# A change to a kernel

A Trainium2 kernel in raw Bass. Each change is traced through the code before it is run; then its result is given, and at the end why.

## The inputs

From the reference program:

~~~python
D_MODEL = 2048
BATCH = 1
SEQ = 256
DEPTH = 2
MIX = D_MODEL
HALF = MIX // 2
HEAD_DIM = 128
N_HEADS = HALF // HEAD_DIM
POOL_WINDOWS = (2, 4, 8, 16)
POOL_GROUPS = len(POOL_WINDOWS)
POOL_GW = HALF // POOL_GROUPS
MOBA_BLOCK = 256
MOBA_TOPK = 3
MOBA_Q_CHUNK = 64
DSA_TOPK_MAX = 256
DSA_IDX_HEADS = 8
DSA_IDX_DIM = 64
DSA_Q_CHUNK = 128
CONV_WIDTH = 31
N_EVEN = (DEPTH + 1) // 2
N_ODD = DEPTH // 2
EVEN_WIDTHS = (HALF, HALF, HALF, HALF, MIX)
EVEN_IN = 4 * HALF + MIX
ODD_WIDTHS = (HALF, HALF, HALF, DSA_IDX_HEADS * DSA_IDX_DIM, DSA_IDX_HEADS, DSA_IDX_DIM, HALF, HALF, MIX)
ODD_IN = 5 * HALF + DSA_IDX_HEADS * DSA_IDX_DIM + DSA_IDX_HEADS + DSA_IDX_DIM + MIX
EPS = 1e-6
NEG_INF = -1e30
kernel_name = 'hybrid_pool_moba_dsa_conformer_trunk'
_drawn_inputs = setup_inputs
def setup_inputs(seed: int = 0) -> dict:
    key = jax.random.key(seed)
    ks = jax.random.split(key, 18)
    f32 = jnp.float32
    def nrm(k, shape, s):
        return jax.random.normal(k, shape, f32) * s
    return {
        'x': nrm(ks[0], (BATCH, SEQ, D_MODEL), 1.0),
        'c': nrm(ks[1], (BATCH, D_MODEL), 1.0),
        'norm_g': 1.0 + nrm(ks[2], (DEPTH, D_MODEL), 0.02),
        'ada_w': nrm(ks[3], (DEPTH, D_MODEL, 3 * D_MODEL), 0.5 * D_MODEL ** -0.5),
        'ada_b': nrm(ks[4], (DEPTH, 3 * D_MODEL), 0.02),
        'w_out': nrm(ks[5], (DEPTH, MIX, D_MODEL), MIX ** -0.5),
        'ev_w_in': nrm(ks[6], (N_EVEN, D_MODEL, EVEN_IN), D_MODEL ** -0.5),
        'pool_w': nrm(ks[7], (N_EVEN, POOL_GROUPS, POOL_GW, POOL_GW), POOL_GW ** -0.5),
        'pool_scale': 1.0 + nrm(ks[8], (N_EVEN, HALF), 0.1),
        'moba_qn': 1.0 + nrm(ks[9], (N_EVEN, HEAD_DIM), 0.02),
        'moba_kn': 1.0 + nrm(ks[10], (N_EVEN, HEAD_DIM), 0.02),
        'od_w_in': nrm(ks[11], (N_ODD, D_MODEL, ODD_IN), D_MODEL ** -0.5),
        'dsa_qn': 1.0 + nrm(ks[12], (N_ODD, HEAD_DIM), 0.02),
        'dsa_kn': 1.0 + nrm(ks[13], (N_ODD, HEAD_DIM), 0.02),
        'conv_w': nrm(ks[14], (N_ODD, CONV_WIDTH, HALF), CONV_WIDTH ** -0.5),
        'conv_b': nrm(ks[15], (N_ODD, HALF), 0.02),
        'conv_ln_g': 1.0 + nrm(ks[16], (N_ODD, HALF), 0.02),
        'conv_ln_b': nrm(ks[17], (N_ODD, HALF), 0.02),
    }
def setup_inputs(seed=0):
    import zlib
    import numpy as np
    out = dict(_drawn_inputs(seed))
    spreads = {}
    factors = {'norm_g': 5.089,
     'ada_b': 2.986,
     'pool_scale': 3.602,
     'moba_qn': 8.0,
     'moba_kn': 8.0,
     'dsa_qn': 8.0,
     'dsa_kn': 8.0,
     'conv_b': 8.0,
     'conv_ln_g': 8.0,
     'conv_ln_b': 8.0}
    for name, (base, spread) in spreads.items():
        noise = np.random.default_rng([zlib.crc32(name.encode()), seed]).standard_normal(out[name].shape)
        drawn = base * np.exp(spread * noise) if base else spread * noise
        out[name] = __import__('jax').numpy.asarray(drawn.astype(out[name].dtype))
    for name, factor in factors.items():
        out[name] = (out[name] * factor).astype(out[name].dtype)
    return out
~~~

## The kernel

This version passes the check below. Parts that the changes do not touch are left out, as marked.

~~~python
from contextlib import ExitStack
import concourse.bass as bass
from concourse import mybir
F32 = mybir.dt.float32
F32R = mybir.dt.float32r
ALU = mybir.AluOpType
ACT = mybir.ActivationFunctionType
AX_X = mybir.AxisListType.X
P = 128
D_MODEL = 2048
SEQ = 256
HALF = D_MODEL // 2
KC = D_MODEL // P
HC = HALF // P
QT = SEQ // P
# ... lines 16 to 24 left out
U0, Q0, V0, G0, O0 = 0, 8, 24, 32, 48
AB1, QI1, KW1, Q1, V1, G1, O1 = 64, 80, 84, 85, 101, 109, 125
N_SLABS = 141
AHEAD = 2
K0, K1 = Q0 + 8, Q1 + 8
# ... lines 30 to 32 left out
FIRST = 4 * UNITS
# ... lines 34 to 39 left out
WIDE = (12, 8)
UNSPLIT = WIDE[0]
# ... lines 42 to 60 left out
def conv_plan():
    ops = [(2 * m + s, k) for m in range(HC // 2) for k in range(CONV_WIDTH) for s in range(2)]
    plan, n = {}, 0
    for w0, w1, taps in ((72, 86, 7), (86, 94, 8), (94, 98, 3), (98, 101, 8), (101, 102, 4), (102, 104, 7),
                         (104, 106, 4), (106, 110, 6)):
        for w in range(w0, w1):
            plan[w] = ops[n:n + taps]
            assert all(w > max(AB1 + 2 * j + 1, AB1 + WIDE[1] - 1) for j, _ in plan[w])
# ... lines 69 to 71 left out
def build(nc, xT, params, pool_w, w_slabs, ada_units, x1_dram, outT):
    ctx = ExitStack()
    with ctx:
        def sb(name, shape, dt=F32):
            return ctx.enter_context(nc.sbuf_tensor(name, shape, dt))
        def sem(name):
            return ctx.enter_context(nc.semaphore(name))
# ... lines 79 to 87 left out
        X = sb("X", [P, KC, SEQ])
        V = sb("V", [P, QT, HALF])
        Y = sb("Y", [P, HC, SEQ])
        U = sb("U", [P, HC, PAD + SEQ])
        T = sb("T", [P, 2, SEQ])
        SG = sb("SG", [P, 2, SEQ])
        SP = sb("SP", [P, 2, KEYS])
        PTs = sb("PTs", [P, 2, KEYS])
        KD = sb("KD", [P, QT, P])
# ... lines 97 to 100 left out
        ones = sb("ones", [P, P])
# ... lines 102 to 110 left out
        st = sb("st", [P, 5, 2 * KC])
        rr = sb("rr", [P, 2 * KC])
        nm = sb("nm", [P, 2, QT])
        ls = sb("ls", [P, 2, QT])
        rl = sb("rl", [P, 2, QT])
        m8 = sb("m8", [P, QT, 8])
        wi = sb("wi", [P, QT, IDX_HEADS])
        lnh = sb("lnh", [P, 2 * HC])
# ... lines 119 to 124 stand in the diff
        VX = V[:].rearrange("p a (b t) -> p (a b) t", t=SEQ)
        KT = X[:, HC:2 * HC, :].rearrange("p a t -> p (a t)").rearrange("p (q n) -> p q n", q=QT)
        PW = V[:].rearrange("p a (b c) -> p (a b) c", c=512).rearrange("p g (k n) -> p g k n", k=2)
        poolA, poolB = (t[:].rearrange("p a b -> p (a b)")[:, 0:2 * (SEQ + 16)].rearrange("p (c t) -> p c t", c=2)
                        for t in (SP, PTs))
        par_in, x_in, pw_in = sem("par_in"), sem("x_in"), sem("pw_in")
        raw_in = [sem(f"raw_in{i}") for i in range(4)]
        y_in = [sem(f"y_in{i}") for i in range(2)]
# ... lines 133 to 136 left out
        z_free = [sem(f"z_free{i}") for i in range(2)]
# ... lines 138 to 150 left out
        root_done = sem("root_done")
        diag_ready = sem("diag_ready")
        spread = sem("spread")
        rr_ready = sem("rr_ready")
        r_copied = sem("r_copied")
        q_read = sem("q_read")
        s_read = sem("s_read")
        xr_done = sem("xr_done")
# ... lines 159 to 165 stand in the diff
        gain_ready = sem("gain_ready")
        xr_in = [sem(f"xr_in{i}") for i in range(4)]
        store = [sem(f"store{i}") for i in range(4)]
        last_store = sem("last_store")
        d_ready, pool_mm, pool_out = sem("d_ready"), sem("pool_mm"), sem("pool_out")
        kdiag, kb_done, kmul = sem("kdiag"), sem("kb_done"), sem("kmul")
        ds_ready, scored, s_added, max_done = sem("ds_ready"), sem("scored"), sem("s_added"), sem("max_done")
        exp_done, p_scaled, pt_done, pt_copied = sem("exp_done"), sem("p_scaled"), sem("pt_done"), sem("pt_copied")
# ... lines 174 to 183 left out
        def run(eng, w0, w1, step):
            with eng.Fori(0, (w1 - w0) // 2) as t:
                step(w0, t)
                step(w0 + 1, t)
            if (w1 - w0) % 2:
                step(w1 - 1, None)
        def now(w, t):
            return w if t is None else w + 2 * t
        def unit_slot(n):
            return n % 8 if n < FIRST else n % 4
        def unit_uses(n, t):
            uses = n // 8 + 1 if n < FIRST else FIRST // 8 + (n - FIRST) // 4 + 1
            return uses if t is None else uses + t
# ... lines 197 to 208 left out
        def x_written(eng, layer, count):
            last = (O0, O1)[layer] + count - 1
            for w in (last - 1, last):
                eng.wait_ge(z_free[w % 2], w // 2 + 2)
# ... lines 213 to 216 left out
        def bank_uses(w, t):
            return w // 2 if t is None else w // 2 + t
# ... lines 219 to 225 left out
        def load_slab(eng, w, t):
            for half in range(2):
# ... lines 228 to 231 left out
                elif w > UNSPLIT:
                    eng.wait_ge(lo_done, 2 * now(w, t) + half + 1)
# ... lines 234 to 237 left out
                k0 = K0 if w < V0 else K1
                if k0 <= w < k0 + HC:
                    second = (w - k0) % 2
                    k = 8 * second + 4 * half
                    eng.dma_start(raw[:, slot].rearrange("p (a k) n -> p a (k n)", a=2),
                                  w_slabs[bass.ds(now(w - second, t), 2), :, k:k + 4, :]
                                  .rearrange("a p k n -> p a (k n)")).then_inc(raw_in[slot], 16)
                    continue
                eng.dma_start(raw[:, slot], w_slabs[bass.ds(now(w, t), 1), :, 8 * half:8 * half + 8, :]
                              .rearrange("a p k n -> p (a k) n")).then_inc(raw_in[slot], 16)
        @block.sync
        def _(sp):
# ... lines 250 to 252 left out
            def load_units(n, count, t):
                for u in range(count):
# ... lines 255 to 259 left out
                    sp.dma_start(unit_at(n + u), ada_units[bass.ds(unit, 1)].rearrange("a p n -> p (a n)"))\
# ... lines 261 to 282 left out
            def step(w, t):
                load_slab(sp, w + AHEAD, t)
                load_units(*units_at(w), t)
            for w0, w1 in ((13, 14), (14, 22), (22, 34), (34, 48), (48, 62), (62, 72),
                           (72, 91), (91, 99), (99, 110), (110, 125), (125, 131),
                           (131, 132), (132, N_SLABS - AHEAD)):
                if w0 in (13, 34, 62, 110, 131):
                    for w in range(w0, w1):
                        step(w, None)
                else:
                    run(sp, w0, w1, step)
            for j in range(KC - 4, KC):
                w = O1 + j
                sp.wait_ge(z_free[w % 2], w // 2 + 2)
# ... lines 297 to 299 left out
        def _(pool):
            n = [0]
            def own(ins):
                n[0] += 1
                ins.then_inc(pool_self, 1)
                pool.wait_ge(pool_self, n[0])
# ... lines 306 to 308 left out
            pool.memset(ones[:], 1.0).then_inc(const, 1)
            own(pool.memset(ident[:], 0.0))
            pool.affine_select(out=ident[:], in_=ident[:], compare_op=ALU.not_equal, fill=1.0, base=0,
                               pattern=[[-1, P]], channel_multiplier=1).then_inc(const, 1)
            pool.memset(U[:, :, 0:PAD], 0.0).then_inc(const, 1)
            pool.iota(rc[:], pattern=[[1, 16]], base=1, channel_multiplier=0,
                      allow_small_or_imprecise_dtypes=True).then_inc(const, 1)
            for c0, c1, q0 in ((0, P, 0), (P, KEYS, P)):
                own(pool.iota(D[:, c0:c1], pattern=[[1, c1 - c0]], base=-q0, channel_multiplier=-1,
                              allow_small_or_imprecise_dtypes=True))
                own(pool.affine_select(out=D[:, c0:c1], in_=D[:, c0:c1], compare_op=ALU.is_ge, fill=-BIG,
                                       base=q0, pattern=[[-1, c1 - c0]], channel_multiplier=1))
# ... lines 321 to 326 stand in the diff
                    a = HC * layer + h
                    if a >= 2:
                        pool.wait_ge(s_added, a - 1)
                    pool.tensor_scalar(DS[:, a % 2, :], mask[:], 2.0 ** -(h + 1), None, ALU.mult)\
                        .then_inc(ds_ready, 1)
            def load_x(layer, m):
                src = xT if layer == 0 else x1_dram
                if m >= 2:
                    pool.wait_ge(pv_done, HC * (layer + 1))
# ... lines 336 to 342 left out
                pool.dma_start(out, src[:, 4 * m:4 * m + 4, :]).then_inc(xr_in[m], 16)
            def add_square(j):
                pool.wait_ge(sq_done, KC + j + 1)
                if j == 0:
                    own(pool.tensor_copy(squares, T[:, 0, :]))
                else:
                    own(pool.tensor_tensor(squares, squares, T[:, j % 2, :], ALU.add))
                pool.sem_inc(stat_done, 1)
            def store_x(layer, m):
                x_written(pool, layer, 4 * (m + 1))
                pool.dma_start((x1_dram if layer == 0 else outT)[:, 4 * m:4 * m + 4, :],
                               X[:, 4 * m:4 * m + 4, :]).then_inc(store[m], 16)
            clear(2)
            clear(3)
# ... lines 357 to 362 stand in the diff
            slopes(0, range(0, 2))
            clear(7)
            slopes(0, range(2, HC))
            load_x(0, 2)
            load_x(0, 3)
            own(pool.memset(PTs[:, 0, :], 0.0))
            for c0, c1, q0 in ((0, P, 0), (P, KEYS, P)):
                pool.affine_select(out=PTs[:, 0, c0:c1], in_=PTs[:, 0, c0:c1], compare_op=ALU.is_ge,
                                   fill=NEG_INF, base=q0, pattern=[[-1, c1 - c0]],
# ... lines 372 to 375 left out
            add_square(1)
            clear(9)
            for m in range(3):
                for j in range(4 * m + 2, 4 * m + 6):
                    add_square(j)
                store_x(0, m)
            clear(10)
            store_x(0, 3)
# ... lines 384 to 389 stand in the diff
                pool.wait_ge(store[m], 16)
            load_x(1, 2)
            load_x(1, 3)
            load_x(1, 0)
            load_x(1, 1)
            for m in range(3):
                store_x(1, m)
            for m in range(3):
                pool.wait_ge(store[m], 32)
        @block.scalar
        def _(act):
# ... lines 401 to 403 left out
            def own(ins):
                n[0] += 1
                ins.then_inc(act_seq, 1)
                act.wait_ge(act_seq, n[0])
            def hi(w, t, halves=(0, 1)):
                for half in halves:
# ... lines 410 to 415 left out
                    if w >= UNSPLIT + 2:
                        act.wait_ge(pe_half, 2 * now(w, t) + half + 1)
                    act.activation(whi[:, slot], raw[:, slot], ACT.Copy).then_inc(hi_done, 1)
            def product(w, t):
                act.wait_ge(pe_half, 2 * now(w, t) + 2 + 4)
# ... lines 421 to 423 left out
            def square_x(i, j):
                if i >= 2:
                    act.wait_ge(stat_done, i - 1)
                act.activation(T[:, i % 2, :], X[:, j, :], ACT.Square).then_inc(sq_done, 1)
# ... lines 428 to 438 left out
                    act.wait_ge(xr_done, KC * layer + j + 1)
                    act.activation(hhi[:, j, :], X[:, j, :], ACT.Identity, bias=mod[:, col:col + 1])\
                        .then_inc(hhi_done, 1)
            def step_qk(w, t, q0, kind, layer):
                hi(w + AHEAD, t)
                evict_qk(w, t, q0, kind, layer)
            def evict_qk(w, t, q0, kind, layer):
                product(w, t)
# ... lines 447 to 452 stand in the diff
                if (w - k0) % 2:
                    product(w, None)
                    bank = Z[(k0 + pair) % 2]
                    act.activation(KT[:, :, 2 * P * pair:2 * P * (pair + 1)],
                                   bank[:].rearrange("p (a b) -> p a b", a=QT), ACT.Copy)
                    if pair:
                        b = (k0 + pair - 1) % 2
                        act.wait_ge(z_free[b], (k0 + 1 - b) // 2 + 1 + 2 * ((pair - 1) // 2 + 1))
                    for n in range(4):
                        q, h = n // 2, 2 * pair + n % 2
                        ins = act.activation(SG[:, q, n % 2 * P:(n % 2 + 1) * P], bank[:, n * P:(n + 1) * P],
                                             ACT.Square, accum_out=ksum[:, q, h:h + 1])
                    ins.then_inc(z_free[(k0 + pair) % 2], 2)
            def evict_v(w, v0, layer):
                pair = (w - v0) // 2
                if (w - v0) % 2:
                    product(w, None)
                    act.activation(V[:, :, 2 * P * pair:2 * P * (pair + 1)],
                                   Z[(v0 + pair) % 2][:].rearrange("p (a b) -> p a b", a=QT), ACT.Copy)\
                       .then_inc(z_free[(v0 + pair) % 2], 2)
            def tanh_gate(w, t, g0, layer):
                product(w, t)
                i = KC * layer + now(w, t) - g0
                if t is not None or i >= 2:
                    act.wait_ge(gated, i - 1)
                act.activation(T[:, w % 2, :], Z[w % 2][:, 0:SEQ], ACT.Tanh, scale=0.5).then_inc(tanh_done, 1)
            def round_gated(w, t, g0, layer):
                c = now(w, t) - g0
                act.wait_ge(gated, KC * layer + c + 1)
                act.activation(ghi[:, bass.ds(c, 1), :].rearrange("p a t -> p (a t)"), SG[:, w % 2, :],
# ... lines 483 to 487 left out
            def attend(layer, i):
                if 0 <= i + 2 < HC:
# ... lines 490 to 494 left out
                    for q in range(QT):
# ... lines 496 to 509 left out
                if 0 <= i < HC:
                    a = HC * layer + i
                    act.wait_ge(max_done, a + 1)
                    for q, (c0, c1) in enumerate(((0, P), (P, KEYS))):
# ... lines 514 to 526 left out
            for l in range(2):
                own(act.activation(qgain[:, l:l + 1], par[:, C_QK + 2 * l:C_QK + 2 * l + 1], ACT.Copy,
# ... lines 529 to 536 left out
            root(0, QT)
# ... lines 538 to 549 left out
            act.wait_ge(pe_half, 2 * WIDE[0] + 4)
            act.wait_ge(hlo_done, KC)
            for s in range(8):
                read = act.activation(U[:, s, PAD:PAD + SEQ], wide(s), ACT.Copy)
                if s < 4:
                    read.then_inc(z_free[s // 2], 3)
                else:
                    read.then_inc(s_read, 1)
                if s == 1:
                    hi(13, None)
            for i in range(4):
# ... lines 561 to 567 stand in the diff
            pool_evict(0)
            step_qk(15, None, Q0, "q", 0)
            for w in range(K0, V0):
                hi(w + AHEAD, None)
                evict_k(w, K0)
                if w < K0 + 2:
                    pool_evict(w - K0 + 1)
            for w in range(V0, G0 + 5):
                hi(w + AHEAD, None)
# ... lines 577 to 588 left out
            def square_new(j, t):
                w = O0 + j
                act.wait_ge(z_free[w % 2], bank_uses(w, t) + 2)
                act.wait_ge(stat_done, KC + now(j, t) - 1)
                act.activation(T[:, j % 2, :], flat(X[:, bass.ds(now(j, t), 1), :]), ACT.Square)\
# ... lines 594 to 607 left out
            root(2, QT)
# ... lines 609 to 618 left out
            def step_ab(w, t):
# ... lines 620 to 622 left out
                if w % 2 == 0:
                    if t is not None or pair > 0:
                        act.wait_ge(u_done, pair if t is None else pair + t)
                    act.activation(T[:, 0, :], Z[0][:, 0:SEQ], ACT.Copy, scale=0.5).then_inc(z_free[0], 1)
                else:
                    act.activation(T[:, 1, :], Z[1][:, 0:SEQ], ACT.Tanh, scale=0.5).then_inc(z_free[1], 1)
# ... lines 629 to 631 left out
            act.wait_ge(pe_half, 2 * (AB1 + WIDE[1]) + 4)
            for pair in range(4):
                half_a, tanh_b = (T, SG)[pair % 2][:, 0, :], (T, SG)[pair % 2][:, 1, :]
                if pair >= 2:
                    act.wait_ge(u_done, pair - 1)
                for out, s, func in ((half_a, 2 * pair, ACT.Copy), (tanh_b, 2 * pair + 1, ACT.Tanh)):
                    read = act.activation(out, wide(s), func, scale=0.5)
                    if pair < 2:
                        read.then_inc(z_free[pair], 2)
# ... lines 641 to 646 left out
            def step_qi(w, t):
                hi(w + AHEAD, t)
                product(w, t)
                act.activation(QI[:, bass.ds(now(w, t) - QI1, 1), :].rearrange("p a t -> p (a t)"),
                               Z[w % 2][:, 0:SEQ], ACT.Copy).then_inc(z_free[w % 2], 1)
# ... lines 652 to 654 left out
            act.activation(KW[:], Z[KW1 % 2][:, 0:SEQ], ACT.Copy).then_inc(z_free[KW1 % 2], 1)
            step_qk(85, None, Q1, "q", 1)
            for w in range(86, 94):
                if w < K1:
                    step_qk(w, None, Q1, "q", 1)
                else:
                    hi(w + AHEAD, None)
                    evict_k(w, K1)
# ... lines 663 to 668 left out
            for w in range(94, V1):
                hi(w + AHEAD, None)
                evict_k(w, K1)
# ... lines 672 to 679 left out
            for w in range(V1, 117):
                if w == 114:
                    root(4, QT)
# ... lines 683 to 705 left out
        def _(pe):
            for b in range(2):
                pe.sem_inc(z_free[b], 1)
            mm = nc.tensor.matmul
            def keep_warm(count, bank=PT):
                for _ in range(count):
                    mm(bank[:, 0:P], ones[:], ident[:], start=True, stop=True)
            def slab(w, t, ahi, alo, gated_last=None, between=None):
                out = Z[w % 2][:, 0:SEQ]
                pe.wait_ge(z_free[w % 2], bank_uses(w, t) + 1)
                for half in range(2):
                    s = half_slot(w, half)
                    pe.wait_ge(lo_done, 2 * now(w, t) + half + 1 + 4)
                    for k in range(8):
# ... lines 720 to 722 left out
                        mm(out, whi[:, s, k, :], ahi[:, c, :], start=(c == 0), stop=False)
                        mm(out, whi[:, s, k, :], alo[:, c, :], start=False, stop=False)
                        last = mm(out, wlo[:, s, k, :], ahi[:, c, :], start=False, stop=(c == KC - 1))
# ... lines 726 to 728 left out
            def slab_both(w, t, gated_last=None, between=None):
                out = Z[w % 2]
                pe.wait_ge(z_free[w % 2], bank_uses(w, t) + 1)
                for half in range(2):
                    s = half_slot(w, half)
                    pe.wait_ge(lo_done, 2 * now(w, t) + half + 1 + 4)
                    for k in range(8):
# ... lines 736 to 738 left out
                        if c:
                            mm(out[:, 0:SEQ], wlo[:, s, k, :], ghi[:, c, :], start=False, stop=False,
                               skip_group_check=True)
                        last = mm(out[:], whi[:, s, k, :], flat(both_g[:, c]), start=(c == 0), stop=(c == KC - 1),
                                  skip_group_check=True)
                        if c == 0:
                            mm(out[:, 0:SEQ], wlo[:, s, k, :], ghi[:, c, :], start=False, stop=False,
# ... lines 746 to 749 left out
            def wide_chunk(layer, w0, c):
                count = WIDE[layer]
                pe.wait_ge(hhi_done, KC * layer + c + 1)
                for s in range(count):
# ... lines 754 to 757 left out
                    mm(wide(s), whi[:, slot, k, :], hhi[:, c, :], start=(c == 0 and s % 2 == 0), stop=False,
                       skip_group_check=True)
                    mm(wide(s), wlo[:, slot, k, :], hhi[:, c, :], start=False, stop=False, skip_group_check=True)
                pe.wait_ge(hlo_done, KC * layer + c + 1)
                for s in range(count):
                    half, k = (count * c + s) // 8, (count * c + s) % 8
                    last = mm(wide(s), whi[:, half_slot(w0, half), k, :], hlo[:, c, :], start=False,
# ... lines 765 to 767 left out
            def unsplit_chunk(c):
                pe.wait_ge(h_done, c + 1)
                for s in range(WIDE[0]):
                    half, k = (WIDE[0] * c + s) // 8, (WIDE[0] * c + s) % 8
# ... lines 772 to 774 left out
                    last = mm(wide(s), raw[:, slot, k, :], X[:, c, :], start=(c == 0 and s % 2 == 0), stop=(c == KC - 1),
# ... lines 776 to 778 left out
            def slab_h(w, t):
                slab(w, t, hhi, hlo)
            def slab_g(w, t):
                slab(w, t, ghi, glo)
            def by_token(bank, chunk, first, last):
                for q in range(QT):
                    ins = mm(bank[:, q:q + 1], chunk[:, q * P:(q + 1) * P], ones[:, 0:1],
                             start=(first and q == 0), stop=last, skip_group_check=True)
                return ins
            def x_stat(i, runtime=None):
                pe.wait_ge(sq_done, (i if runtime is None else runtime) + 1)
                by_token(M, T[:, i % 2, :], i % KC == 0, i % KC == KC - 1).then_inc(stat_done, 1)
            def spread_token(i):
                pe.wait_ge(diag_ready, i + 1)
                for q in range(QT):
                    ins = mm(XB[:, q * P:(q + 1) * P], ones[:], KD[:, q, :], start=True, stop=True)
                ins.then_inc(spread, 1)
            def reduce_part(p, j, half=False):
# ... lines 797 to 799 left out
                        pe.wait_ge(mod_done, p)
                    if p >= 6:
                        pe.wait_ge(o_copied, HC if p < 10 else 2 * HC)
                ins = mm(O[:, j:j + 1], acc[:, p % 2, j * P:(j + 1) * P], ones[:, 0:1], start=True, stop=True)
                if j == HC - 1:
                    ins.then_inc(mod_sum, 1)
                return ins
            def reduce_piece(p):
                for j in range(HC):
# ... lines 809 to 820 stand in the diff
                pe.wait_ge(d_ready, g + 1)
                if g:
                    pe.wait_ge(pool_out, 2 * g)
                for o in range(2):
                    for k in range(2):
                        ins = mm(PT[:, o * SEQ:(o + 1) * SEQ], PW[:, g, k, o * P:(o + 1) * P],
                                 Y[:, 2 * g + k, :], start=(k == 0), stop=(k == 1))
                ins.then_inc(pool_mm, 1)
            def slab_v(w, v0, keys=False):
# ... lines 830 to 832 left out
                if not second:
                    pe.wait_ge(z_free[b], (v0 + 1 - b) // 2 + 1 + 2 * (pair // 2))
                for half in range(2):
                    s = half_slot(w, half)
                    pe.wait_ge(lo_done, 2 * w + half + 1 + 4)
                    for k in range(4):
# ... lines 839 to 843 left out
                        for q in range(QT):
# ... lines 845 to 847 left out
                            mm(out, hhi[:, c, tokens], upper, start=(c == 0 and q == 0), stop=False,
                               skip_group_check=True)
                            mm(out, hlo[:, c, tokens], upper, start=False, stop=False, skip_group_check=True)
                            last = mm(out, hhi[:, c, tokens], lower, start=False, stop=(c == KC - 1),
                                      skip_group_check=True)
                    last.then_inc(pe_half, 1)
            def attend(layer, v0, w):
                i = w - v0 - 3
                if 0 <= i + 1 < HC:
# ... lines 857 to 860 left out
                    for q in range(QT):
                        ins = nc.tensor.transpose(M[:, q * P:(q + 1) * P], KD[:, q, :], ident[:])
                    ins.then_inc(kb_done, 1)
                if 0 <= i < HC:
# ... lines 865 to 871 left out
                    mm(S[a % 2][:, 0:P], X[:, i, 0:P], keys[:, 0, :], start=True, stop=True)
                    mm(S[a % 2][:, P:KEYS].rearrange("p (a n) -> p a n", a=2), X[:, i, P:SEQ], keys,
# ... lines 874 to 885 left out
                if 0 <= i - 2 < HC:
# ... lines 887 to 889 left out
                    pe.wait_ge(z_free[b], (v0 + 1 - b) // 2 + 1 + 2 * (h // 4 + 1))
# ... lines 891 to 893 left out
                    mm(O[:, 0:SEQ], V[:, 0, h * P:(h + 1) * P], PTs[:, a % 2, 0:SEQ], start=True, stop=False)
                    mm(O[:, P:SEQ], V[:, 1, h * P:(h + 1) * P], PTs[:, a % 2, SEQ:KEYS],
                       start=False, stop=True).then_inc(pv_done, 1)
            def logits(hh):
                c, p0 = hh // 2, IDX_DIM * (hh % 2)
                keys = KW if p0 == 0 else KI
                if hh == 0:
                    pe.wait_ge(z_free[KW1 % 2], KW1 // 2 + 2)
# ... lines 902 to 906 left out
                mm(S[hh % 2][:, 0:P], QI[p0:p0 + IDX_DIM, c, 0:P], keys[p0:p0 + IDX_DIM, 0:P],
                   start=True, stop=True)
                mm(S[hh % 2][:, P:KEYS], QI[p0:p0 + IDX_DIM, c, P:SEQ], keys[p0:p0 + IDX_DIM, :],
# ... lines 910 to 922 left out
            for c in range(12):
                p = c // GROUP
                if c % GROUP == 0 and p not in halved:
# ... lines 926 to 928 left out
                    keep_warm(6, M)
                if c % GROUP == GROUP - 1 and p + 1 in halved:
                    reduce_half(p + 1, 0)
                if c % GROUP == 1 and p in halved:
                    reduce_half(p, 1)
                unsplit_chunk(c)
            unsplit_chunk(12)
            unsplit_chunk(13)
            pe.wait_ge(ada_done, UNITS * 4 + 4)
            for j in range(4, HC):
                reduce_part(3, j)
# ... lines 940 to 966 stand in the diff
                    reduce_piece(4)
            for w in range(V0, G0 + 5):
                if w == V0 + 4:
                    reduce_piece(5)
                if w < G0:
                    slab_v(w, V0)
                else:
                    slab_h(w, None)
# ... lines 975 to 977 left out
            run(pe, 37, 42, slab_h)
            slab(42, None, hhi, hlo, between=with_piece(6))
            run(pe, 43, O0, slab_h)
# ... lines 981 to 986 left out
            by_token(M, squares, True, False)
# ... lines 988 to 998 left out
                if c == 2 * GROUP:
                    reduce_piece(9)
                wide_chunk(1, AB1, c)
            run(pe, AB1 + WIDE[1], KW1, slab_h)
            slab_h(KW1, None)
            slab_h(85, None)
            pe.wait_ge(z_free[KW1 % 2], KW1 // 2 + 2)
            for q in range(QT):
# ... lines 1007 to 1018 stand in the diff
                    slab_v(w, V1)
                elif w == 113:
                    pe.wait_ge(ln_sq, 1)
                    slab(w, None, hhi, hlo, between=lambda c: c < HC and
                         by_token(XB, U[:, c, 0:SEQ], c == 0, c == HC - 1))
                    pe.sem_inc(var_mm, 1)
                else:
                    slab_h(w, None)
                attend(1, V1, w)
                if w == 110:
                    pe.wait_ge(conv_seq, N_TAPS)
                    for j in range(HC):
                        ins = mm(XB[:, 0:SEQ], ones[:], Y[:, j, :], start=(j == 0), stop=(j == HC - 1))
# ... lines 1032 to 1034 left out
            run(pe, 117, 124, slab_h)
# ... lines 1036 to 1042 left out
        def _(dve):
# ... lines 1044 to 1049 left out
            def lo(w, t, halves=(0, 1)):
                for half in halves:
                    s = half_slot(w, half)
                    dve.wait_ge(hi_done, 2 * now(w, t) + half + 1)
# ... lines 1054 to 1056 left out
            def add_units(first, count, t):
                for u in range(count):
# ... lines 1059 to 1063 left out
                    dve.scalar_tensor_tensor(acc[:, p % 2, :], unit_at(first + u), cact[:, bass.ds(k, 1)],
                                             acc[:, p % 2, :], ALU.mult, ALU.add).then_inc(ada_done, 1)
# ... lines 1066 to 1071 left out
            def half_units(first, count):
                for unit in range(first, first + count):
# ... lines 1074 to 1078 left out
                    seq(dve.scalar_tensor_tensor(out, unit_at(unit)[:, 0:half], cact[:, k:k + 1], out,
                                                 ALU.mult, ALU.add))
                    settle()
                    dve.scalar_tensor_tensor(out, unit_at(unit)[:, half:], cact[:, k + 1:k + 2], out,
                                             ALU.mult, ALU.add).then_inc(ada_done, 1)
            def keep_cols(p, c0, c1):
                return dve.tensor_tensor(mod[:, p * HC + c0:p * HC + c1], O[:, c0:c1],
                                         par[:, C_ADAB + p * HC + c0:C_ADAB + p * HC + c1], ALU.add)
# ... lines 1087 to 1089 left out
            def gain_cols(layer, g, h0, h1):
                p, j = H_PIECE[layer][g], GROUP * g + 2 * h0
                col = C_NORM + KC * layer + j
                scales = mod[:, p * HC + 4 * h0:p * HC + 4 * h1].rearrange("p (h c) -> p h c", c=4)[:, :, 0:2]
                out, gain = (a.rearrange("p (h c) -> p h c", c=2) for a in (
                    hgain[:, j:j + 2 * (h1 - h0)], par[:, col:col + 2 * (h1 - h0)]))
                return dve.scalar_tensor_tensor(out, scales, 1.0, gain, ALU.add, ALU.mult)
            def make_gain(layer, g, h0=0):
                dve.wait_ge(mod_done, H_PIECE[layer][g] + 1)
                gain_cols(layer, g, h0, 2).then_inc(gain_ready, 1)
            def rsqrt(i, cols, src, count, keys=None):
                a, s, r, y = (st[:, k, 0:cols] for k in (0, 1, 2, 3))
# ... lines 1102 to 1108 stand in the diff
                dve.wait_ge(root_done, i + 1)
                seq(dve.reciprocal(r, s))
                settle()
                seq(dve.tensor_tensor(y, r, r, ALU.mult))
                settle()
                seq(dve.scalar_tensor_tensor(st[:, 4, 0:cols], y, -0.5, a, ALU.mult, ALU.mult))
                settle()
                seq(dve.scalar_tensor_tensor(rr[:, 0:cols], st[:, 4, 0:cols], 1.5, r, ALU.add, ALU.mult))
                settle()
            def token_diag():
                for q in range(QT):
# ... lines 1120 to 1129 left out
            def lower_h(layer, j):
# ... lines 1131 to 1137 left out
                dve.scalar_tensor_tensor(hlo[:, j, :], X[:, j, :], mod[:, col:col + 1],
                                         hhi[:, j, :].bitcast(F32), ALU.add, ALU.subtract).then_inc(hlo_done, 1)
# ... lines 1140 to 1145 left out
            def gate(w, t, g0, layer):
                i = KC * layer + now(w, t) - g0
                half, j = (w - g0) // HC, now(w, t) - g0 - HC * ((w - g0) // HC)
                src = (Y, X)[half] if layer == 0 else (X, Y)[half]
                factor = 0.25 if (layer == 1 and half == 1) else 0.5
                dve.wait_ge(tanh_done, i + 1)
                dve.scalar_tensor_tensor(SG[:, w % 2, :], T[:, w % 2, :], 1.0, Z[w % 2][:, 0:SEQ],
                                         ALU.add, ALU.mult).then_inc(z_free[w % 2], 1)
                if src is X and t is None:
                    dve.wait_ge(o_copied, i + 1 - HC * (1 + layer) if layer == 0 else HC + (w - g0) + 1)
                dve.wait_ge(z_free[w % 2], bank_uses(w, t) + 2)
                dve.scalar_tensor_tensor(SG[:, w % 2, :], flat(src[:, bass.ds(j, 1), :]), factor,
                                         SG[:, w % 2, :], ALU.mult, ALU.mult).then_inc(gated, 1)
            def split_gated(w, t, g0, layer):
                c = now(w, t) - g0
                dve.wait_ge(ghi_done, KC * layer + c + 1)
                dve.tensor_tensor(flat(glo[:, bass.ds(c, 1), :]), SG[:, w % 2, :],
                                  flat(ghi[:, bass.ds(c, 1), :]).bitcast(F32), ALU.subtract)\
                    .then_inc(glo_done, 1)
            def add_x(w, t, o0, layer):
                j = now(w, t) - o0
                second, seg = (w - o0) // HC, (w - o0) % HC
                dve.wait_ge(pe_half, 2 * now(w, t) + 2 + 4)
                gcol = GATE[layer] * HC
                seg = seg if t is None else seg + 2 * t
                x = VX[:, bass.ds(seg, 1), :] if second else U[:, bass.ds(seg, 1), PAD:PAD + SEQ]
                out, factor = flat(X[:, bass.ds(j, 1), :]), mod[:, bass.ds(gcol + j, 1)]
                if layer == 1:
                    seq(dve.scalar_tensor_tensor(out, Z[w % 2][:, 0:SEQ], factor, flat(x), ALU.mult, ALU.add))
                    settle()
                    dve.scalar_tensor_tensor(out, Z[w % 2][:, SEQ:2 * SEQ], factor, out,
                                             ALU.mult, ALU.add).then_inc(z_free[w % 2], 1)
                    return
                dve.scalar_tensor_tensor(out, Z[w % 2][:, 0:SEQ], factor, flat(x),
                                         ALU.mult, ALU.add).then_inc(z_free[w % 2], 1)
            def pool_branch(g):
                win = 2 ** (g + 1)
                u = U[:, 2 * g:2 * g + 2, PAD - 16:PAD + SEQ]
                src, s, bufs = u, 1, (poolA, poolB)
                for lev in range(g + 1):
                    dst = bufs[lev % 2]
                    seq(dve.tensor_tensor(dst[:, :, s:SEQ + 16] if lev == 0 else dst[:, :, 2 * s - 1:SEQ + 16],
                                          src[:, :, s:SEQ + 16] if lev == 0 else src[:, :, 2 * s - 1:SEQ + 16],
                                          src[:, :, 0:SEQ + 16 - s] if lev == 0 else
                                          src[:, :, s - 1:SEQ + 16 - s], ALU.add))
                    settle()
                    src, s = dst, 2 * s
                d = Y[:, 2 * g:2 * g + 2, :]
                seq(dve.scalar_tensor_tensor(d, src[:, :, 16:], 1.0 / win, u[:, :, 16:], ALU.mult, ALU.subtract))
                settle()
                for c in range(2):
                    seq(dve.tensor_tensor(src[:, c, 16:16 + win], src[:, c, 16:16 + win], rc[:, 0:win], ALU.mult))
                settle()
                for c in range(2):
                    ins = dve.tensor_tensor(d[:, c, 0:win], src[:, c, 16:16 + win], u[:, c, 16:16 + win],
# ... lines 1201 to 1205 left out
            def attend(layer, i):
                if 0 <= i + 1 < HC:
                    a = HC * layer + i + 1
                    dve.wait_ge(kb_done, a + 1)
                    dve.tensor_scalar(KT[:, :, (i + 1) * P:(i + 2) * P],
                                      M[:, 0:SEQ].rearrange("p (q n) -> p q n", q=QT),
                                      par[:, C_QK + 2 * layer + 1:C_QK + 2 * layer + 2], None,
                                      ALU.mult).then_inc(kmul, 1)
                if 0 <= i < HC:
# ... lines 1215 to 1219 left out
                    for q, (c0, c1) in enumerate(((0, P), (P, KEYS))):
                        ins = dve.scalar_tensor_tensor(SP[:, a % 2, c0:c1], S[a % 2][:, c0:c1],
                                                       rr[:, KC * q + i:KC * q + i + 1], DS[:, a % 2, c0:c1],
                                                       ALU.mult, ALU.add)
# ... lines 1224 to 1227 left out
                if 0 <= i < HC:
                    settle()
                    dve.wait_ge(s_added, a0(layer, i) + 1)
                    for q, (c0, c1) in enumerate(((0, P), (P, KEYS))):
# ... lines 1232 to 1239 left out
            def divide(layer, i):
                if 0 <= i < HC:
# ... lines 1242 to 1245 left out
                    for q, (c0, c1) in enumerate(((0, P), (P, KEYS))):
# ... lines 1247 to 1251 left out
            def conv(w):
                for j, k in plan.get(w, ()):
                    wcol = C_CW + j * CONV_WIDTH + k
                    if k == 0:
                        dve.wait_ge(u_done, max(4, j + 1))
                        ins = dve.tensor_scalar(Y[:, j, :], U[:, j, 0:SEQ], par[:, wcol:wcol + 1],
                                                par[:, C_CB + j:C_CB + j + 1], ALU.mult, ALU.add)
                    else:
                        dve.wait_ge(conv_seq, taps[0] - 1)
                        ins = dve.scalar_tensor_tensor(Y[:, j, :], U[:, j, k:k + SEQ], par[:, wcol:wcol + 1],
                                                       Y[:, j, :], ALU.mult, ALU.add)
# ... lines 1263 to 1265 left out
            seq(dve.tensor_scalar(ctmp[:], ctmp[:], 1.0, None, ALU.add))
# ... lines 1267 to 1294 left out
            rsqrt(0, QT, M[:, 0:QT], D_MODEL)
# ... lines 1296 to 1329 left out
            dve.wait_ge(z_free[0], WIDE[0] // 2 + 1)
            pool_branch(0)
            plain(13, None)
            dve.wait_ge(z_free[1], WIDE[0] // 2 + 1)
# ... lines 1334 to 1338 left out
            plain(17, None)
            pool_branch(3)
            dve.wait_ge(acc_zero, 6)
            run(dve, 18, 20, plain)
            run(dve, 20, 22, plain)
            keep_piece(4)
            run(dve, 22, V0, plain)
            def attention_step(w, v0, g0, layer, more=None):
                i = w - v0 - 3
# ... lines 1348 to 1357 stand in the diff
                lo(w + AHEAD, None, (1,))
                if w > g0:
                    split_gated(w - 1, None, g0, layer)
                if w >= g0:
                    gate(w, None, g0, layer)
            for w in range(V0, G0 + 5):
                if w == V0 + 5:
                    keep_piece(5)
                attention_step(w, V0, G0, 0)
            def step_g(g0, layer):
                def step(w, t):
                    plain(w, t)
                    split_gated(w - 1, t, g0, layer)
                    gate(w, t, g0, layer)
                return step
# ... lines 1373 to 1376 left out
            def step_o(o0, layer):
                def step(w, t):
                    last = w + AHEAD >= N_SLABS
                    if not last:
                        lo(w + AHEAD, t, (0,))
                    units(w, t)
                    add_x(w, t, o0, layer)
                    if not last:
                        lo(w + AHEAD, t, (1,))
                return step
# ... lines 1387 to 1410 left out
            rsqrt(2, QT, M[:, 0:QT], D_MODEL)
# ... lines 1412 to 1435 left out
            def conv_silu(w):
                for j in range(2 * (w - 116), 2 * (w - 115)):
                    dve.wait_ge(ln_act, j + 1)
                    dve.scalar_tensor_tensor(Y[:, j, :], U[:, j, 0:SEQ], 1.0, Y[:, j, :],
                                             ALU.add, ALU.mult).then_inc(ln_out, 1)
# ... lines 1441 to 1443 left out
            for pair in range(4):
                half_a, tanh_b = (T, SG)[pair % 2][:, 0, :], (T, SG)[pair % 2][:, 1, :]
                if pair < 2:
                    dve.wait_ge(z_free[pair], (AB1 + WIDE[1]) // 2 + 1)
                else:
                    dve.wait_ge(s_read, 4 + 2 * (pair - 1))
                dve.scalar_tensor_tensor(U[:, pair, PAD:PAD + SEQ], tanh_b, 1.0, half_a,
                                         ALU.add, ALU.mult).then_inc(u_done, 1)
# ... lines 1452 to 1457 left out
            for w in range(AB1 + WIDE[1], 117):
                if w == 111:
                    dve.wait_ge(mean_mm, 1)
                    for j in range(HC):
                        seq(dve.scalar_tensor_tensor(Y[:, j, :], XB[:, 0:SEQ], -1.0 / HALF, Y[:, j, :],
                                                     ALU.mult, ALU.add))
                    settle()
                    dve.sem_inc(ln_sub, 1)
                if w == 114:
                    dve.wait_ge(var_mm, 1)
                    rsqrt(4, QT, XB[:, 0:QT], HALF)
# ... lines 1469 to 1476 left out
                if w < QI1 and w % 2:
                    j = (w - AB1) // 2
                    dve.wait_ge(z_free[1], w // 2 + 2)
                    dve.wait_ge(z_free[0], w // 2 + 2)
                    dve.scalar_tensor_tensor(U[:, j, PAD:PAD + SEQ], T[:, 1, :], 1.0, T[:, 0, :],
                                             ALU.add, ALU.mult).then_inc(u_done, 1)
                conv(w)
                if w == 85:
                    dve.wait_ge(wt_done, 1)
                    seq(dve.tensor_scalar(wi[:], XB[:, 0:SEQ].rearrange("p (a b) -> p a b", a=QT)
# ... lines 1487 to 1489 left out
                if 86 <= w < 94:
# ... lines 1491 to 1496 left out
                    for q, (c0, c1) in enumerate(((0, P), (P, KEYS))):
                        dve.scalar_tensor_tensor(PTs[:, 0, c0:c1], SP[:, hh % 2, c0:c1], wi[:, q, hh:hh + 1],
                                                 PTs[:, 0, c0:c1], ALU.mult, ALU.add).then_inc(score, 1)
                if 94 <= w < 98:
                    if w == 94:
                        dve.wait_ge(score, 2 * IDX_HEADS)
                    for r in range(2):
                        for q, (c0, c1) in enumerate(((0, P), (P, KEYS))):
                            seq(dve.max(m8[:, q, :], PTs[:, r, c0:c1]))
                        settle()
                        for q, (c0, c1) in enumerate(((0, P), (P, KEYS))):
                            seq(dve.match_replace(PTs[:, 1 - r, c0:c1], m8[:, q, :], PTs[:, r, c0:c1], -3e38))
                        settle()
                if w == 98:
                    seq(dve.tensor_scalar(MK[:], PTs[:, 0, :], -2e38, -BIG, ALU.is_ge, ALU.mult))
                    settle()
                    dve.tensor_tensor(MK[:], MK[:], D[:], ALU.add).then_inc(mask_ready, 1)
# ... lines 1514 to 1538 left out
def kernel(**inputs):
# ... lines 1540 to 1545 left out
    def cols(v):
        return v.reshape(-1, P).T
# ... lines 1548 to 1564 left out
    w_slabs = np.concatenate([wide(w_slabs[:WIDE[0]]), w_slabs[WIDE[0]:V0], by_token(w_slabs[V0:G0]), w_slabs[G0:AB1],
                              wide(w_slabs[AB1:AB1 + WIDE[1]]), w_slabs[AB1 + WIDE[1]:V1], by_token(w_slabs[V1:G1]),
                              w_slabs[G1:]])
    def piece(a, kind, layer, n):
        if kind == "gate":
            return a[layer][..., 2 * D_MODEL + PIECE * n:2 * D_MODEL + PIECE * (n + 1)]
        parts = []
        for at in (GROUP * P * n, GROUP * P * n + 2 * P):
            parts += [a[layer][..., D_MODEL + at:D_MODEL + at + 2 * P], a[layer][..., at:at + 2 * P]]
        return np.concatenate(parts, axis=-1)
# ... lines 1575 to 1585 left out
    arrays = {
        "xT": inputs["x"][0].T.reshape(KC, P, SEQ).transpose(1, 0, 2),
# ... lines 1588 to 1600 left out
    return np.ascontiguousarray(outT.transpose(1, 0, 2).reshape(D_MODEL, SEQ).T)[None]
~~~

## The check

Each version is built for the chip and then run in the instruction-level simulator with its race detector on. The run must end, and the outputs must be finite and agree with the reference within bounds. A version can fail by a data race, a semaphore race, a deadlock, NaN or inf, wrong values, a read of memory that it has not written, or a refusal by the build. The simulator fills memory that was never written with NaN and refuses most reads of bytes that still belong to an earlier tile.

## Change 1, to the kernel above

~~~diff
--- before.py
+++ after.py
@@ -119,6 +119,7 @@
         qgain = sb("qgain", [P, 2])
         ksum = sb("ksum", [P, QT, HC])
         rc = sb("rc", [P, 16])
+        qsum = sb("qsum", [P, 2, QT, HC])
         psum = [ctx.enter_context(nc.psum_tensor(f"bank{i}", [P, 512], F32)) for i in range(8)]
         Z, S, PT, O, M, XB = psum[0:2], psum[2:4], psum[4], psum[5], psum[6], psum[7]
         squares = SP[:, 0, 0:SEQ]
@@ -159,7 +160,7 @@
         h_done = sem("h_done")
         hhi_done = sem("hhi_done")
         hlo_done = sem("hlo_done")
-        qk_stat = sem("qk_stat")
+        q_sum = sem("q_sum")
         tanh_done = sem("tanh_done")
         gated = sem("gated")
         ghi_done, glo_done = sem("ghi_done"), sem("glo_done")
@@ -321,6 +322,10 @@
             def clear(piece):
                 pool.wait_ge(mod_sum, piece - 1)
                 pool.memset(acc[:, piece % 2, :], 0.0).then_inc(acc_zero, 1)
+            def q_stats(layer, h, squared):
+                own(pool.partition_all_reduce(squared, squared, P, bass.bass_isa.ReduceOp.add))
+                for q in range(QT):
+                    pool.dma_start(qsum[:, layer, q, h:h + 1], squared[0:1, q * P:(q + 1) * P]).then_inc(q_sum, 16)
             def slopes(layer, heads=range(HC)):
                 mask = D if layer == 0 else MK
                 for h in heads:
@@ -357,6 +362,12 @@
             clear(4)
             clear(5)
             pool.dma_start(PW, pool_w).then_inc(pw_in, 16)
+            for h in range(4):
+                pool.wait_ge(q_read, h + 1)
+                q_stats(0, h, (T, SG)[h // 2][:, h % 2, :])
+            for w in range(WIDE[0], K0):
+                pool.wait_ge(z_free[w % 2], w // 2 + 2)
+                q_stats(0, w - Q0, T[:, w % 2, :])
             clear(6)
             load_x(0, 0)
             load_x(0, 1)
@@ -384,6 +395,9 @@
             clear(11)
             pool.wait_ge(z_free[KW1 % 2], KW1 // 2 + 2)
             pool.dma_start(KI[IDX_DIM:2 * IDX_DIM, :], KW[0:IDX_DIM, :]).then_inc(ki_in, 16)
+            for w in range(Q1, K1):
+                pool.wait_ge(z_free[w % 2], w // 2 + 2)
+                q_stats(1, w - Q1, T[:, w % 2, :])
             pool.wait_ge(mask_ready, 1)
             slopes(1)
             for m in range(4):
@@ -447,6 +461,10 @@
                 gain = qgain[:, layer:layer + 1] if kind == "q" else 1.0
                 act.activation(X[:, bass.ds(now(w, t) - q0, 1), :].rearrange("p a t -> p (a t)"),
                                Z[w % 2][:, 0:SEQ], ACT.Copy, scale=gain)
+                h = w - q0
+                if h >= (4 if layer == 0 else 2):
+                    done = h - 1 if layer or h > 5 else 2
+                    act.wait_ge(q_sum, 16 * QT * (HC * layer + done))
                 act.activation(T[:, w % 2, :], Z[w % 2][:, 0:SEQ], ACT.Square).then_inc(z_free[w % 2], 1)
             def evict_k(w, k0):
                 pair = (w - k0) // 2
@@ -561,7 +579,6 @@
                 act.activation(X[:, i, :], wide(8 + i), ACT.Copy, scale=qgain[:, 0:1])
                 act.activation((T, SG)[i // 2][:, i % 2, :], wide(8 + i), ACT.Square).then_inc(q_read, 1)
             hi(14, None)
-            act.wait_ge(qk_stat, 4)
             evict_qk(12, None, Q0, "q", 0)
             step_qk(13, None, Q0, "q", 0)
             step_qk(14, None, Q0, "q", 0)
@@ -809,12 +826,6 @@
                     reduce_part(p, j)
             def with_piece(p):
                 return lambda c: c < HC and reduce_part(p, c)
-            def qk_stats(w, t, q0):
-                pe.wait_ge(z_free[w % 2], bank_uses(w, t) + 2)
-                for q in range(QT):
-                    ins = mm(M[:, bass.ds(q * KC + now(w, t) - q0, 1)], T[:, w % 2, q * P:(q + 1) * P],
-                             ones[:, 0:1], start=True, stop=True)
-                ins.then_inc(qk_stat, 1)
             def pool_product(g):
                 if g == 0:
                     pe.wait_ge(pw_in, 16)
@@ -940,27 +951,13 @@
             keep_warm(6, M)
             unsplit_chunk(14)
             unsplit_chunk(15)
-            def slab_stat(q0):
-                def step(w, t):
-                    slab_h(w, t)
-                    qk_stats(w - 1, t, q0)
-                return step
             slab_h(12, None)
-            for i in range(4):
-                pe.wait_ge(q_read, i + 1)
-                for q in range(QT):
-                    ins = mm(M[:, q * KC + i:q * KC + i + 1], (T, SG)[i // 2][:, i % 2, q * P:(q + 1) * P],
-                             ones[:, 0:1], start=True, stop=True)
-                ins.then_inc(qk_stat, 1)
             slab_h(13, None)
-            qk_stats(12, None, Q0)
-            slab_stat(Q0)(14, None)
+            slab_h(14, None)
             pool_product(0)
-            slab_stat(Q0)(15, None)
+            slab_h(15, None)
             for w in range(K0, V0):
                 slab_v(w, K0, keys=True)
-                if w == K0:
-                    qk_stats(w - 1, None, Q0)
                 if w < K0 + 2:
                     pool_product(w - K0 + 1)
                 if w == 20:
@@ -1007,12 +1004,11 @@
                 ins = nc.tensor.transpose(XB[:, q * P:(q + 1) * P], KW[:, q * P:(q + 1) * P], ident[:])
             ins.then_inc(wt_done, 1)
             for w in range(86, K1):
-                slab_stat(Q1)(w, None)
+                slab_h(w, None)
                 logits(w - 86)
             for w in range(K1, V1):
                 slab_v(w, K1, keys=True)
                 if w == K1:
-                    qk_stats(w - 1, None, Q1)
                     logits(w - 86)
             for w in range(V1, 117):
                 if w < G1:
@@ -1102,7 +1098,7 @@
                 if keys is not None:
                     parts = a.rearrange("p (q n) -> p q n", q=QT)
                     seq(dve.tensor_scalar(parts[:, :, HC:KC], keys, 1.0 / count, EPS, ALU.mult, ALU.add))
-                    a, src = parts[:, :, 0:HC], src.rearrange("p (q n) -> p q n", q=QT)[:, :, 0:HC]
+                    a = parts[:, :, 0:HC]
                     settle()
                 dve.tensor_scalar(a, src, 1.0 / count, EPS, ALU.mult, ALU.add).then_inc(var_ready, 1)
                 a = st[:, 0, 0:cols]
@@ -1348,10 +1344,10 @@
                 lo(w + AHEAD, None, (0,))
                 divide(layer, i - 1)
                 if w == v0:
-                    dve.wait_ge(qk_stat, HC * (layer + 1))
+                    dve.wait_ge(q_sum, 16 * QT * HC * (layer + 1))
                     for b in range(2):
                         dve.wait_ge(z_free[b], (v0 + 1 - b) // 2 + 1)
-                    rsqrt(2 * layer + 1, 2 * KC, M[:, 0:2 * KC], P, ksum[:])
+                    rsqrt(2 * layer + 1, 2 * KC, qsum[:, layer, :, :], P, ksum[:])
                     dve.sem_inc(rr_ready, 1)
                 attend(layer, i)
                 units(w, None)
~~~

### Trace

1. The hunks, in order.
 - New SBUF `qsum` [P, 2, QT, HC]: 2·2·8·4 = 128 bytes per partition.
 - Semaphore `qk_stat` becomes `q_sum`.
 - Pool gains `q_stats`: an in-place `partition_all_reduce` over `squared`, then two DMAs into columns of `qsum`, each adding 16 to `q_sum`.
 - Pool's layer 0 calls: h=0..3 on T/SG after `q_read`, then w=12..15 on T after `z_free`, ahead of `clear(6)`.
 - Pool's layer 1 calls: w=85..92, ahead of `mask_ready`.
 - ScalarE `evict_qk`: a `q_sum` wait before the Square into T.
 - ScalarE's `qk_stat` wait of 4 goes.
 - PE's `qk_stats` and `slab_stat`, with their matmuls into M, go.
 - `rsqrt` takes `src` unsliced.
 - DVE waits `q_sum` at w == v0 and reads `qsum[:, layer, :, :]`.

2. Constants: Q0=8, K0=16, V0=24, Q1=85, K1=93, V1=101, HC=8, QT=2, `WIDE[0]`=12. Loop `range(12, 16)` gives h=4..7 and `range(85, 93)` gives h=0..7. All 16 heads occur once, each adding 32, so `q_sum` ends at 256 after layer 0 and 512 after layer 1. DVE's `16 * QT * HC * (layer + 1)` is 256 and 512. These two totals require every DMA issued up to that point.

3. Do the Pool waits on `z_free` have the right values? PE adds 1 to each bank. The wide eviction adds 3 for each of s=0,1 to bank 0 and s=2,3 to bank 1, so each reaches 7. For w=12 the wait is 12//2+2 = 8, which the Square's `then_inc(z_free[w % 2], 1)` meets. For w=13 it is 8 on bank 1, and for w=14,15 it is 9. For w=85 it is 44 on bank 1 and for w=92 it is 48 on bank 0, the old `bank_uses(w)+2`. These close.

4. Can Pool's new place deadlock? `clear(5)` needs `mod_sum` ≥ 4, which PE gives when `reduce_part(3, j)` ends, before the Q slabs. Pool then waits for `q_read`, which ScalarE issues without a `q_sum` wait. At h=4 ScalarE waits for 64, and Pool supplies four heads (128) without needing h=4 evicted. At h=6 the wait is 160, with h=4 already supplied from w=12; at h=7 it is 192. `clear(6)` needs `mod_sum` ≥ 5, which PE reaches with `reduce_piece(4)` at w=20, so it was late anyway. In layer 1, h=2 waits 16·2·(8+1)=288, which h=0 of that layer supplies. `mask_ready` comes from DVE at w=98 and the DVE wait for 512 is at w=101. No cycle appears.

5. Is `done` the right set for slot reuse? T slot 0 holds h=0, 4, 6; slot 1 holds h=1, 5, 7; SG holds h=2,3. h=4 and h=5 wait for "2 heads" (64), meaning h=0,1. h=6 waits for 5 heads (160), covering h=4; h=7 for 6 (192), covering h=5. The first SG write in `evict_k`, at w=17, comes after the h=7 wait on the same engine, which is intended to cover h=2,3. In layer 1, h=7 waits 16·2·(8+6)=448, covering h=5 in the same slot. As a head count the arithmetic is right.

6. Does a head count on `q_sum` mean that those heads have landed? In `q_stats`, `own` waits for the all-reduce, then `pool.dma_start(qsum[...], squared[0:1, ...]).then_inc(q_sum, 16)` runs for q=0 and q=1. Nothing in Pool waits for `q_sum`. After h=0's two DMAs, Pool waits only for `q_read` (2, 3 and 4) and its own all-reduces, then issues h=1's, h=2's and h=3's. Eight DMAs, worth 128, may be in flight while ScalarE waits for 64.

7. What orders those eight? The Trainium skill's DMA page says a DMA's sixteen engine shares finish independently and that two in-flight DMAs sharing a semaphore can let an intermediate threshold pass before the earlier one has landed; it asks for one semaphore per in-flight slot. A common Pool queue does not give completion order. So 64 can be formed from portions of h=1, h=2 and h=3 while a portion of h=0's read of T slot 0 remains.

8. Does another wait cover this? At h=4 ScalarE passes `act.wait_ge(q_sum, 64)` and immediately writes `T[:, 0, :]` with the Square. The former `act.wait_ge(qk_stat, 4)` is removed, and `product(12)` waits for PE's `pe_half`, which now has no link to these DMAs. The Pool all-reduce for h=3 orders earlier all-reduces, not earlier DMAs. The suspicion stands: the wait is met by different increments, and an overlap of the T write with the DMA read is its consequence.

9. Other instances: at h=6 the threshold 160 may be met while w=13's DMAs (h=5) are also in flight, giving up to 192. In layer 1, 288 at h=2 stands beside h=1's DMAs, total 320. The pattern recurs.

10. `qsum` reads: DVE waits for the full 256 or 512. Layer 1's DMAs cannot add before layer 0's 256 is consumed, since their Squares follow layer 0 attention. All columns of `qsum[:, layer]` are written by then. The source shape [P, 2, 8] equals `parts[:, :, 0:HC]`. SBUF input for DVE is legal.

11. Numerics: the all-reduce puts the per-token sum over 128 partitions in each row; row 0 supplies 128 tokens, one per destination partition, matching the old M layout `q*KC + h`. Source [1, 128] and destination [128, 1] both hold 128 elements. The Trainium skill does not say whether the builder accepts unequal shapes here; this remains a smaller risk of refusal. Pool touches only SBUF.

12. Later T reuse: `tanh_gate` at w=32 follows attention, which needs `rr` after DVE's full wait, so h=6 and h=7 are finished. The removed PE blocks leave no wait on `qk_stat` in the diff's surroundings, and M loses a writer and, in DVE's `rsqrt` call, a reader.

13. Weighing: totals, slots and progress close. What does not close is the partial threshold on `q_sum`, first met at ScalarE's wait for 64 before w=12's Square, on every schedule where heads 2 and 3 are issued without h=0's completion being awaited. The T overwrite is the data side of the same fault, but the ambiguous wait comes first. The forecast is a semaphore race, with a builder refusal of the DMA shapes and a pass as the alternatives.

Verdict before the run: it fails with a semaphore race (chance of passing: 25 in 100).

### Result

The version failed with a semaphore race.

~~~text
SemaphoreRace: Activation (I-1468) waits for semaphore $146 q_sum >= 64, which can be met by Pool (I-1053) (incremented it to 16), Pool (I-1054) (incremented it to 32), Pool (I-1058) (incremented it to 48), Pool (I-1059) (incremented it to 64) and also by Pool (I-1058) (incremented it to 48), Pool (I-1059) (incremented it to 64), Pool (I-1063) (incremented it to 80), Pool (I-1064) (incremented it to 96): on hardware the wait may pass after either.
~~~

## Trying a fix

Steps 6 to 8 found it: `q_sum >= 64` is meant to count heads 0 and 1 (I-1053, I-1054, I-1058, I-1059), but I-1063 and I-1064, head 2's DMAs, may stand in for head 0's. Pool must await each head's total in `q_stats`, which serves every caller.

~~~diff
--- before.py
+++ after.py
@@ -327,4 +327,5 @@
                 for q in range(QT):
                     pool.dma_start(qsum[:, layer, q, h:h + 1], squared[0:1, q * P:(q + 1) * P]).then_inc(q_sum, 16)
+                pool.wait_ge(q_sum, 16 * QT * (HC * layer + h + 1))
             def slopes(layer, heads=range(HC)):
                 mask = D if layer == 0 else MK
~~~

Heads run in order 0 to 7 in each layer, so Pool's new waits are 32, 64, up to 512, each the full total issued so far. Every later increment then follows those that a ScalarE or DVE wait counts. Pool waits only for its own DMAs, so no cycle arises. The remaining risks are the in-place all-reduce and the row-to-column DMA, whose values have not yet been confirmed, or a lost ordering that the removed PE waits supplied. Chance of passing: 80 in 100.

The patched version passed the check.

The pass confirms that awaiting each head's total in `q_stats` removes the race and closes no cycle; the patched version was not run on a chip. The patch cures the fault: head h+1's DMAs are issued only after head h's have landed. It gives up the overlap of one head's DMAs with Pool's next all-reduce. Because every caller goes through `q_stats`, the thresholds 160 and 192, and 288 to 448 in steps of 32, are covered too, and the printed code shows no other place to mend.

## Why change 1 failed

The rule that decides the case is in the message and on the Trainium skill's DMA page: DMAs in flight together on one semaphore fill each other's counts, so a threshold below their sum does not tell which has landed.

Before the change PE read the squares. Its matmuls run in order and the last of each head added 1 to `qk_stat`, so `act.wait_ge(qk_stat, 4)` named heads 0 to 3. For heads 6 and 7, `product(w, t)` waited for a slab that PE issued after the statistics of the head two before.

The values could also go wrong on a chip: the sixteen engines finish independently, and the page reports stale data on trn2 from such sharing. This kernel on a chip is not run.

The trace in hindsight. Steps 6, 7 and 8 decided it, and they hold: nothing in Pool waits for `q_sum`, completion order is not given by the queue, and no other wait covers the overwrite of T. Step 7 adds portions of several heads to the whole-head mix that the message shows. Recounted: totals 256 and 512, `z_free` waits 8, 8, 9, 9, then from 44 to 48, `q_sum` waits of ScalarE 64 (heads 4 and 5), 160 and 192 in layer 0, and 288 to 448 in steps of 32 in layer 1.

Step 11 is wrong that `qsum` matches the old layout `q*KC + h`: within a layer its columns stand at `q*HC + h`, which is why `rsqrt` no longer slices `src`. Step 11's doubt about the [1, 128] to [128, 1] DMA is settled for this check: the patched version keeps those shapes and passes, values included. The pass also supports step 4 on progress. Step 9's later thresholds were not reported in the failing run; the patch covers them too. Step 12 partly rests on left-out lines.

To carry over. When a change puts several DMAs on one semaphore, look for increments that a wait does not count. Such an increment is safe when it is ordered after the wait, or after the increments that the wait counted; if it is ordered after neither, it can stand in for a counted one. Awaiting each group in full before issuing the next, or giving each reused buffer its own semaphore, removes the doubt.
